# Feed-forward hidden blocks are turned to feature-major by 16-bit DMA transposes instead of TensorE, with the scheduling of that work moved

A Trainium2 kernel in Tile, reviewed for correctness before it was run.

## The reference

~~~python
import jax, jax.numpy as jnp
from jax import lax
import numpy as np
D_MODEL = 2048
BATCH = 1
SEQ = 256
DEPTH = 1
MEM_LEN = 256
NORM_EPS = 1e-6
D_FF = 5632
ATTN_HEADS = 16
ATTN_KV_HEADS = 4
ATTN_GROUP = ATTN_HEADS // ATTN_KV_HEADS
HEAD_DIM = 64
WINDOW = 128
BLOCK = 128
ATTN_WIDTH = ATTN_HEADS * HEAD_DIM
KV_WIDTH = ATTN_KV_HEADS * HEAD_DIM
RWKV_HEADS = 16
RWKV_HEAD_SIZE = 64
RWKV_WIDTH = RWKV_HEADS * RWKV_HEAD_SIZE
DECAY_RANK = 64
AAA_RANK = 64
GATE_RANK = 160
GN_EPS = 64e-5
RWKV_COLS = 3 * RWKV_WIDTH + DECAY_RANK + AAA_RANK + GATE_RANK
GATE_COLS = 2 * D_MODEL
IN_COLS = ATTN_WIDTH + 2 * KV_WIDTH + RWKV_COLS + GATE_COLS
CROSS_HEADS = 4
CROSS_HEAD_DIM = 128
CROSS_WIDTH = CROSS_HEADS * CROSS_HEAD_DIM
NEG_INF = -1e30
kernel_name = "hybrid_swa_sink_rwkv7_gated_macaron"
def rms_norm(x, g):
    xf = x.astype(jnp.float32)
    y = xf * lax.rsqrt(jnp.mean(xf * xf, axis=-1, keepdims=True) + NORM_EPS)
    return (y * g.astype(jnp.float32)).astype(x.dtype)
def swiglu(h, w_gate, w_up, w_down):
    return (jax.nn.silu(h @ w_gate) * (h @ w_up)) @ w_down
def token_shift(p, mu):
    p_prev = jnp.pad(p, ((0, 0), (1, 0), (0, 0)))[:, :-1]
    return p + (p_prev - p) * mu
def sliding_window_attention(q, k, v, sinks):
    B, T = q.shape[0], q.shape[1]
    nb = T // BLOCK
    qb = q.reshape(B, nb, BLOCK, ATTN_KV_HEADS, ATTN_GROUP, HEAD_DIM)
    def band(t):
        cur = t.reshape(B, nb, BLOCK, ATTN_KV_HEADS, HEAD_DIM)
        prev = jnp.concatenate([jnp.zeros_like(cur[:, :1]), cur[:, :-1]], axis=1)
        return jnp.concatenate([prev, cur], axis=2)
    kb, vb = band(k), band(v)
    s = jnp.einsum('bnqhgd,bnkhd->bnhgqk', qb, kb).astype(jnp.float32) * (HEAD_DIM ** -0.5)
    qi = jnp.arange(BLOCK)[:, None]
    ki = jnp.arange(2 * BLOCK)[None, :]
    dist = qi + BLOCK - ki
    blk = jnp.arange(nb)[:, None, None]
    valid = (dist >= 0) & (dist < WINDOW) & (blk * BLOCK + ki - BLOCK >= 0)
    s = jnp.where(valid[None, :, None, None], s, NEG_INF)
    sink = sinks.astype(jnp.float32).reshape(1, 1, ATTN_KV_HEADS, ATTN_GROUP, 1, 1)
    m = jnp.maximum(jnp.max(s, axis=-1, keepdims=True), sink)
    e = jnp.exp(s - m)
    p = e / (jnp.sum(e, axis=-1, keepdims=True) + jnp.exp(sink - m))
    o = jnp.einsum('bnhgqk,bnkhd->bnqhgd', p.astype(v.dtype), vb)
    return o.reshape(B, T, ATTN_WIDTH)
def rwkv7_scan(r, w, k, v, a, b):
    B, T, H, N = r.shape
    def step(S, inp):
        r_t, w_t, k_t, v_t, a_t, b_t = inp
        sa = jnp.einsum('bhij,bhj->bhi', S, a_t)
        S = S * w_t[:, :, None, :] + sa[..., None] * b_t[:, :, None, :] + v_t[..., None] * k_t[:, :, None, :]
        return S, jnp.einsum('bhij,bhj->bhi', S, r_t)
    xs = tuple(jnp.moveaxis(t, 1, 0) for t in (r, w, k, v, a, b))
    _, ys = lax.scan(step, jnp.zeros((B, H, N, N), jnp.float32), xs)
    return jnp.moveaxis(ys, 0, 1)
def rwkv7_time_mix(p, mu, w0, w2, a0, a2, g2, k_k, k_a, r_k, ln_w, ln_b):
    B, T = p.shape[0], p.shape[1]
    f32 = jnp.float32
    xs = token_shift(p, mu).astype(f32)
    c = np.cumsum([RWKV_WIDTH, RWKV_WIDTH, RWKV_WIDTH, DECAY_RANK, AAA_RANK]).tolist()
    r, k, v, xw, xa, xg = jnp.split(xs, c, axis=-1)
    w_log = -jax.nn.softplus(-(w0.astype(f32) + jnp.tanh(xw) @ w2.astype(f32))) - 0.5
    a = jax.nn.sigmoid(a0.astype(f32) + xa @ a2.astype(f32))
    g = jax.nn.sigmoid(xg) @ g2.astype(f32)
    hs = lambda t: t.reshape(B, T, RWKV_HEADS, RWKV_HEAD_SIZE)
    r, k, v, a, decay = hs(r), hs(k), hs(v), hs(a), hs(jnp.exp(-jnp.exp(w_log)))
    k_k, k_a, r_k = k_k.astype(f32), k_a.astype(f32), r_k.astype(f32)
    kk = k * k_k
    kk = kk / jnp.maximum(jnp.sqrt(jnp.sum(kk * kk, axis=-1, keepdims=True)), 1e-12)
    k = k * (1.0 + (a - 1.0) * k_a)
    y = rwkv7_scan(r, decay, k, v, -kk, kk * a)
    mean = jnp.mean(y, axis=-1, keepdims=True)
    var = jnp.mean(jnp.square(y - mean), axis=-1, keepdims=True)
    y = ((y - mean) * lax.rsqrt(var + GN_EPS)).reshape(B, T, RWKV_WIDTH)
    y = y * ln_w.astype(f32) + ln_b.astype(f32)
    bonus = jnp.sum(r * k * r_k, axis=-1, keepdims=True) * v
    y = (y + bonus.reshape(B, T, RWKV_WIDTH)) * g
    return y.astype(p.dtype)
def gated_parallel_mixer(x, norm_g, w_in, sinks, mu, w0, w2, a0, a2, g2, k_k, k_a, r_k,
                         ln_w, ln_b, w_proj_attn, w_proj_rwkv, w_out):
    h = rms_norm(x, norm_g)
    p = h @ w_in
    c = np.cumsum([ATTN_WIDTH, KV_WIDTH, KV_WIDTH, RWKV_COLS]).tolist()
    q, k, v, p_rwkv, gates = jnp.split(p, c, axis=-1)
    y_attn = sliding_window_attention(q, k, v, sinks)
    y_rwkv = rwkv7_time_mix(p_rwkv, mu, w0, w2, a0, a2, g2, k_k, k_a, r_k, ln_w, ln_b)
    gate_attn, gate_rwkv = jnp.split(jax.nn.sigmoid(gates), 2, axis=-1)
    merged = gate_attn * (y_attn @ w_proj_attn) + gate_rwkv * (y_rwkv @ w_proj_rwkv)
    return x + merged @ w_out
def memory_cross_attention(x, mem, norm_g, mem_norm_g, w_q, w_kv, w_o):
    B, T = x.shape[0], x.shape[1]
    h = rms_norm(x, norm_g)
    mn = rms_norm(mem, mem_norm_g)
    q = (h @ w_q).reshape(B, T, CROSS_HEADS, CROSS_HEAD_DIM)
    km, vm = jnp.split(mn @ w_kv, 2, axis=-1)
    km = km.reshape(B, -1, CROSS_HEADS, CROSS_HEAD_DIM)
    vm = vm.reshape(B, -1, CROSS_HEADS, CROSS_HEAD_DIM)
    s = jnp.einsum('bthd,bmhd->bhtm', q, km).astype(jnp.float32) * (CROSS_HEAD_DIM ** -0.5)
    pr = jax.nn.softmax(s, axis=-1).astype(vm.dtype)
    o = jnp.einsum('bhtm,bmhd->bthd', pr, vm).reshape(B, T, CROSS_WIDTH)
    return x + o @ w_o
def setup_inputs(seed: int = 0) -> dict:
    key = jax.random.key(seed)
    ks = iter(jax.random.split(key, 40))
    L = DEPTH
    nrm = lambda shape, scale: jax.random.normal(next(ks), shape, jnp.float32) * scale
    gain = lambda shape: 1.0 + nrm(shape, 0.02)
    return {
        "x": nrm((BATCH, SEQ, D_MODEL), 1.0),
        "mem": nrm((BATCH, MEM_LEN, D_MODEL), 1.0),
        "ffn1_norm": gain((L, D_MODEL)),
        "ffn1_w_gate": nrm((L, D_MODEL, D_FF), D_MODEL ** -0.5),
        "ffn1_w_up": nrm((L, D_MODEL, D_FF), D_MODEL ** -0.5),
        "ffn1_w_down": nrm((L, D_FF, D_MODEL), D_FF ** -0.5),
        "mix_norm": gain((L, D_MODEL)),
        "w_in": nrm((L, D_MODEL, IN_COLS), D_MODEL ** -0.5),
        "attn_sinks": nrm((L, ATTN_HEADS), 0.5),
        "rwkv_mu": jax.random.uniform(next(ks), (L, RWKV_COLS), jnp.float32),
        "rwkv_w0": nrm((L, RWKV_WIDTH), 0.5),
        "rwkv_w2": nrm((L, DECAY_RANK, RWKV_WIDTH), DECAY_RANK ** -0.5),
        "rwkv_a0": nrm((L, RWKV_WIDTH), 0.1),
        "rwkv_a2": nrm((L, AAA_RANK, RWKV_WIDTH), AAA_RANK ** -0.5),
        "rwkv_g2": nrm((L, GATE_RANK, RWKV_WIDTH), GATE_RANK ** -0.5),
        "rwkv_k_k": 0.85 + nrm((L, RWKV_HEADS, RWKV_HEAD_SIZE), 0.02),
        "rwkv_k_a": gain((L, RWKV_HEADS, RWKV_HEAD_SIZE)),
        "rwkv_r_k": nrm((L, RWKV_HEADS, RWKV_HEAD_SIZE), 0.1),
        "rwkv_ln_w": gain((L, RWKV_WIDTH)),
        "rwkv_ln_b": nrm((L, RWKV_WIDTH), 0.02),
        "w_proj_attn": nrm((L, ATTN_WIDTH, D_MODEL), ATTN_WIDTH ** -0.5),
        "w_proj_rwkv": nrm((L, RWKV_WIDTH, D_MODEL), RWKV_WIDTH ** -0.5),
        "w_out": nrm((L, D_MODEL, D_MODEL), D_MODEL ** -0.5),
        "cross_norm": gain((L, D_MODEL)),
        "mem_norm": gain((L, D_MODEL)),
        "w_cross_q": nrm((L, D_MODEL, CROSS_WIDTH), D_MODEL ** -0.5),
        "w_cross_kv": nrm((L, D_MODEL, 2 * CROSS_WIDTH), D_MODEL ** -0.5),
        "w_cross_o": nrm((L, CROSS_WIDTH, D_MODEL), CROSS_WIDTH ** -0.5),
        "ffn2_norm": gain((L, D_MODEL)),
        "ffn2_w_gate": nrm((L, D_MODEL, D_FF), D_MODEL ** -0.5),
        "ffn2_w_up": nrm((L, D_MODEL, D_FF), D_MODEL ** -0.5),
        "ffn2_w_down": nrm((L, D_FF, D_MODEL), D_FF ** -0.5),
        "final_norm": gain((D_MODEL,)),
    }
def reference(x, mem, ffn1_norm, ffn1_w_gate, ffn1_w_up, ffn1_w_down, mix_norm, w_in, attn_sinks,
              rwkv_mu, rwkv_w0, rwkv_w2, rwkv_a0, rwkv_a2, rwkv_g2, rwkv_k_k, rwkv_k_a, rwkv_r_k,
              rwkv_ln_w, rwkv_ln_b, w_proj_attn, w_proj_rwkv, w_out, cross_norm, mem_norm,
              w_cross_q, w_cross_kv, w_cross_o, ffn2_norm, ffn2_w_gate, ffn2_w_up, ffn2_w_down,
              final_norm):
    for l in range(DEPTH):
        x = x + 0.5 * swiglu(rms_norm(x, ffn1_norm[l]), ffn1_w_gate[l], ffn1_w_up[l], ffn1_w_down[l])
        x = gated_parallel_mixer(x, mix_norm[l], w_in[l], attn_sinks[l], rwkv_mu[l], rwkv_w0[l],
                                 rwkv_w2[l], rwkv_a0[l], rwkv_a2[l], rwkv_g2[l], rwkv_k_k[l],
                                 rwkv_k_a[l], rwkv_r_k[l], rwkv_ln_w[l], rwkv_ln_b[l],
                                 w_proj_attn[l], w_proj_rwkv[l], w_out[l])
        x = memory_cross_attention(x, mem, cross_norm[l], mem_norm[l], w_cross_q[l],
                                   w_cross_kv[l], w_cross_o[l])
        x = x + 0.5 * swiglu(rms_norm(x, ffn2_norm[l]), ffn2_w_gate[l], ffn2_w_up[l], ffn2_w_down[l])
    return rms_norm(x, final_norm)
_drawn_inputs = setup_inputs
def setup_inputs(seed=0):
    import zlib
    import numpy as np
    out = dict(_drawn_inputs(seed))
    spreads = {}
    factors = {'ffn1_norm': 5.793,
     'mix_norm': 4.503,
     'attn_sinks': 64.0,
     'rwkv_a0': 4.258,
     'rwkv_k_k': 64.0,
     'rwkv_k_a': 8.0,
     'rwkv_ln_w': 64.0,
     'rwkv_ln_b': 64.0,
     'cross_norm': 26.254,
     'mem_norm': 27.13,
     'ffn2_norm': 50.414,
     'final_norm': 7.539,
     'rwkv_w0': 4.789,
     'rwkv_w2': 4.912}
    for name, (base, spread) in spreads.items():
        noise = np.random.default_rng([zlib.crc32(name.encode()), seed]).standard_normal(out[name].shape)
        drawn = base * np.exp(spread * noise) if base else spread * noise
        out[name] = __import__('jax').numpy.asarray(drawn.astype(out[name].dtype))
    for name, factor in factors.items():
        out[name] = (out[name] * factor).astype(out[name].dtype)
    return out
~~~

## The kernel before

This version passed the check below.

Parts that the change does not touch are left out, as marked.

~~~python
from contextlib import ExitStack
import concourse.bass as bass
import concourse.tile as tile
from concourse import mybir
from concourse._compat import with_exitstack
F32 = mybir.dt.float32
F32R = mybir.dt.float32r
AF = mybir.ActivationFunctionType
ALU = mybir.AluOpType
AX = mybir.AxisListType
PSUM = bass.MemoryType.PSUM
DRAM = bass.MemoryType.DRAM
P = 128
T = 256
D = 2048
DFF = 5632
KD = D // P
EPS = 1e-6
GN_EPS = 64e-5
NEG = -1e30
DECAY = 0.6065306597126334
ATTN_W, KV_W, RW = 1024, 256, 1024
C_RW = ATTN_W + 2 * KV_W
C_GATE = C_RW + 3360
KU, KT = 2, 4
UP, DOWN = 2.0**40, 2.0**-40
GROUPS = ((0, 4), (4, 4), (8, 3))
N4 = 23
AHEAD, LOADED = 2, 4
SEVEN, SEVEN_DOWN = (0, 2, 4), ((2, 4, 6), (2, 4))
SEVEN_2, STAGED = (0, 2, 3, 4), (3,)
STAGE_AT = [266 + 2 * n for n in range(10)]
class Act:
    def __init__(self, hi, lo, per):
        self.parts, self.per, self.done = (hi, lo), per, set()
    def at(self, part, c, n=None):
        t, i = self.parts[part][c // self.per], c % self.per
        return t[:, i, :] if n is None else t[:, i : i + n, :]
class Interleave:
    def __init__(self):
        self.groups, self.seen = {}, set()
    def group(self, name, limit):
        self.groups[name] = (limit, [])
    def spawn(self, name, steps):
        self.groups[name][1].append(steps)
    def tick(self):
        for limit, queue in self.groups.values():
            for steps in queue[:limit]:
                if next(steps, self) is self:
                    queue.remove(steps)
    def until(self, met):
        for _ in range(10000):
            if met():
# ... lines 54 to 56 left out
    def drain(self):
        self.until(lambda: not any(q for _, q in self.groups.values()))
def feed_forward_plan(wg, wu, wd, last):
    for j0, nj in GROUPS:
        for j in range(j0, j0 + nj):
            if j == 0:
                for w in (wg, wu):
                    yield w, 0, KD, 0, 512
            else:
                yield (wg, wu), 0, KD, (j * 512, j * 512), SEVEN_2 if last else SEVEN
        yield (wd, wd), 4 * j0, 4 * nj, (0, 512), SEVEN_DOWN[nj < 4]
        if last and (j0, nj) == GROUPS[-1]:
            for n in (2, 3):
                yield wd, 4 * j0, 4 * nj, n * 512, 512
        else:
            yield (wd, wd), 4 * j0, 4 * nj, (1024, 1536), SEVEN_DOWN[1]
def weight_plan(a):
    w = {n: v[0] for n, v in a.items() if n in _INS}
# ... lines 75 to 100 left out
    yield None
    yield from feed_forward_plan(w["ffn2_w_gate"], w["ffn2_w_up"], w["ffn2_w_down"], True)
@with_exitstack
def decoder_layer(ctx: ExitStack, tc: tile.TileContext, a: dict, out: bass.AP):
    nc = tc.nc
    act, dve, pool, pe = nc.scalar, nc.vector, nc.gpsimd, nc.tensor
    cpool = ctx.enter_context(tc.tile_pool(name="const", bufs=1))
    xtp = ctx.enter_context(tc.tile_pool(name="xt", bufs=1))
    wp = ctx.enter_context(tc.tile_pool(name="w", bufs=3))
    stat = ctx.enter_context(tc.tile_pool(name="stat", bufs=3))
    ps = ctx.enter_context(tc.tile_pool(name="ps", bufs=3, space=PSUM))
    dram = ctx.enter_context(tc.tile_pool(name="dram", bufs=1, space=DRAM))
    bg = Interleave()
    bg.group("const", 1)
    bg.group("feat", 1)
    bg.group("attn", 2)
    bg.group("ew", 1)
# ... lines 118 to 123 left out
    def acc():
        return ps.tile([P, 512], F32, tag="acc", name="acc")
    def mm():
        return ps.tile([P, 512], F32, tag="mm", name="mm")
    def tr():
        return ps.tile([P, 512], F32, tag="tr", name="tr", bufs=2)
    def wait_for(name):
        while name not in bg.seen:
            yield
    def idle(n):
        for _ in range(n):
            yield
    def later_by(n, steps):
        yield from idle(n)
        yield from steps
    ones = cpool.tile([P, P], F32, name="ones")
    pool.memset(ones[:], 1.0)
    idle_bank = mm()
    for _ in range(9):
        pe.matmul(idle_bank[:, :P], ones[:], ones[:], start=True, stop=True)
    def select(out, in_, pattern, op, fill, base, mult):
        pool.affine_select(
# ... lines 146 to 148 left out
    ident = cpool.tile([P, P], F32, name="ident")
    select(ident[:], ones[:], [[-1, P]], ALU.is_equal, 0.0, 0, 1)
    cpool.tile([P, P], F32, name="shift")
    def mixer_constants(sp):
        abias = sp.tile([P, 2, P], F32, name="abias")
# ... lines 154 to 156 left out
        keep = sp.tile([P, 2, P], F32, name="keep")
        ups = keep[:, 0, :]
        pool.memset(ups, UP)
        mask3 = sp.tile([P, 3, P], F32, name="mask3")
# ... lines 161 to 163 left out
        sp.tile([P, P], F32, name="pad")
        bdup = sp.tile([P, P], F32, name="bdup")
        center = sp.tile([P, P], F32, name="center")
        bdones = sp.tile([P, P], F32, name="bdones")
        bdmean = sp.tile([P, P], F32, name="bdmean")
# ... lines 169 to 180 left out
        for v in (bdones, bdmean):
            r = sp.tile([P, P], F32R, name="ones_r" + str(len(ones_r)))
            act.copy(r[:], v[:])
            ones_r.append(r)
        return abias, mask3, bdup, center, bdones, ones_r, keep
    sinks = cpool.tile([P, 16], F32, name="sinks")
    cols = cpool.tile([P, 163], F32, name="cols")
    cpool.tile([P, P], F32, name="pad")
# ... lines 189 to 191 left out
    nk_k = cpool.tile([P, 8], F32, name="nk_k")
    ok_a = cpool.tile([P, 8], F32, name="ok_a")
    def late_vectors():
        while "pow" not in at:
            yield
        with tc.issue_after(at["pow"].ins):
            pool.dma_start(sinks[:], a["attn_sinks"].broadcast_to([P, 16]))
            pool.dma_start(cols[:, KD:], a["cols"][:, KD:])
        yield from idle(12)
        dve.tensor_scalar(nk_k[:], k_k, -1.0, None, ALU.mult)
        dve.tensor_scalar(ok_a[:], k_a, -1.0, 1.0, ALU.mult, ALU.add)
    gneps = cpool.tile([P, 1], F32, name="gneps")
    pool.memset(gneps[:], GN_EPS)
    nhalf = cpool.tile([P, 2], F32, name="nhalf")
    pool.memset(nhalf[:], -0.5)
    junk_t = cpool.tile([P, 512], mybir.dt.bfloat16, name="junk")
    W1 = [a[f"ffn1_w_{e}"] for e in ("gate", "up")]
    plan, units, items, ends, staged = [], [], [], [], {}
    for entry in weight_plan(a):
# ... lines 211 to 214 left out
        w, k0, nk, c0, n = entry
        if not isinstance(w, tuple):
            for k in range(k0, k0 + nk, KU):
                items.append(((len(units),), False))
# ... lines 219 to 230 left out
    sums_d = dram.tile([len(staged), P, 4, 512], F32, name="sums")
    at = {"item": 0, "product": 0, "pool": None}
    def tile_of(w, k, m, c0, n):
        if w.tensor is not W1[0].tensor and w.tensor is not W1[1].tensor:
            rows = slice(k * P, (k + m) * P)
            return w[rows, c0 : c0 + n].rearrange("(a p) n -> p a n", p=P)
# ... lines 237 to 239 left out
    def load(u, pieces=None):
        if u >= len(units) or u in raws:
            return
        w, k, c0, n = units[u]
        wide = at["pool"] is not None and (u < ends[0] or u >= ends[1] + LOADED)
        m = 2 if wide else 1
        if wide:
            raw = at["pool"].tile([P, m * KU, n], F32, tag="raw2", name="raw2", bufs=4)
        else:
            raw = wp.tile([P, KU, n], F32, tag="raw", name="raw", bufs=4)
        for i in range(m):
            raws[u + i] = raw[:, i * KU : (i + 1) * KU, :]
        if u in first_unused:
            second = u + 1 in first_unused
            pieces = [(slice(1, 2), nc.sync)] + [(slice(2 + second, 4), nc.sync)]
            if not second:
                pieces = ((slice(1, 4), nc.sync),)
        elif u + 1 in first_unused and wide:
            pieces = ((slice(0, 2), nc.sync), (slice(3, 4), nc.sync))
        for i, queue in pieces or ((slice(0, m * KU), nc.sync),):
            queue.dma_start(raw[:, i], tile_of(w, k + i.start, i.stop - i.start, c0, n))
    def load_rest(u, c, m=KU):
        w, k, c0, n = units[u]
        nc.sync.dma_start(
            raws[u + c // KU][:, c % KU : c % KU + m], tile_of(w, k + c, m, c0, n)
        )
    def load_sums(i):
        if i not in staged or i in summed:
            return
        summed[i] = [
            wp.tile([P, KU, 512], F32, tag="raw", name="raw", bufs=4) for _ in range(2)
        ]
        for e, t in enumerate(summed[i]):
            nc.sync.dma_start(t[:], sums_d[staged[i], :, KU * e : KU * e + KU, :])
    def stage(t4, i, n):
        while at["item"] < STAGE_AT[n]:
            yield
        t = t4("su", (P, KU, 512)), t4("sg", (P, KU, 512))
        for e, v in zip(t, items[i][0][::-1]):
            w, k, c0, _ = units[v]
            nc.sync.dma_start(e[:], tile_of(w, k, KU, c0, 512))
        yield from idle(4)
        u0, u1, g0, g1 = (e[:, c] for e in t for c in range(KU))
        with tc.issue_after(at["lo"].ins):
# ... lines 284 to 286 left out
        with tc.issue_after(at["lo"].ins):
            dve.tensor_tensor(u1, u1, g0, ALU.subtract)
            dve.tensor_tensor(g1, g1, u1, ALU.subtract)
        yield from idle(8)
        for c, e in enumerate(t):
            nc.sync.dma_start(sums_d[n, :, KU * c : KU * c + KU, :], e[:])
    def split_unit(u, rows=slice(0, KU)):
        n, raw = units[u][3], raws[u]
        hi = wp.tile([P, KU, n], F32R, tag="hi", name="hi")
        lo = wp.tile([P, KU, n], F32R, tag="lo", name="lo")
        for s in (slice(0, 1), slice(1, 2)) if u < AHEAD else (rows,):
            at["hi"] = act.copy(hi[:, s], raw[:, s])
            at["lo"] = dve.tensor_tensor(lo[:, s], raw[:, s], f32(hi[:, s]), ALU.subtract)
        return hi, lo
    def two_parts(v, e):
        sp = at["pool"]
        hi = sp.tile([P, KU, 512], F32R, tag="thi" + e, name="thi")
        lo = sp.tile([P, KU, 512], F32R, tag="tlo" + e, name="tlo")
        act.copy(hi[:], v[:])
        dve.tensor_tensor(lo[:], v[:], f32(hi[:]), ALU.subtract)
        return hi, lo
    def divide(i):
# ... lines 309 to 314 left out
        g, u = which
        if not seven:
            parts[i] = split_unit(g), split_unit(u)
            return
        t = summed.get(i)
        if t is None:
            rg, ru = raws[g], raws[u]
            t = [wp.tile([P, KU, 512], F32, tag="raw", name="raw", bufs=4) for _ in range(2)]
# ... lines 323 to 328 left out
    def next_item():
        i = at["item"]
        at["item"] += 1
        u = items[i][0][0]
        for v in range(u, u + (2 * LOADED if at["pool"] is not None else LOADED)):
            load(v)
        divide(i)
# ... lines 336 to 346 left out
    def product(x: Act, w, skew=False, bank=acc):
# ... lines 348 to 350 left out
        o = [bank() for _ in range(2)]
        skewed = range(nk - AHEAD * KU - KU, nk, KU) if skew else range(nk, nk)
        for k in range(0, nk - KU * len(skewed), KU):
            bg.until(lambda: all(k + i in x.done for i in range(KU)))
            u = next_item()
            for t in range(2):
# ... lines 357 to 375 left out
    def combinations(sp, x: Act, seven, name, ready=lambda: True, early=True, n=0):
        pairs = [q for q in range(max(seven) + 1) if early or q in seven]
        n = n or sum(4 if q in seven else 2 for q in pairs)
        parts = [sp.tile([P, n, P], F32R, tag=name + e, name=name + e) for e in ("hi", "lo")]
        c = {"parts": parts, "at": {}, "done": False, "seven": seven, "early": early}
        def work():
            o = 0
            while not ready():
                yield
            for q in pairs:
                while not {2 * q, 2 * q + 1} <= x.done:
                    yield
                t = wp.tile([P, KU, 512], F32, tag="raw", name="raw", bufs=4)
# ... lines 389 to 395 left out
                if q in seven:
# ... lines 397 to 400 left out
                    dve.tensor_tensor(f[:, 3], v[:, 1, 0], f[:, 1], ALU.subtract)
                else:
                    n = 2
                    dve.tensor_tensor(f[:, :2], v[:, :, 0], v[:, :, 1], ALU.subtract)
                yield
                s = slice(o, o + n)
                with tc.issue_after(at["hi"].ins):
                    act.copy(parts[0][:, s], f[:, :n])
                yield
                with tc.issue_after(at["lo"].ins):
# ... lines 411 to 413 left out
                yield
            c["done"] = True
        bg.spawn("mem", work())
        return c
    def product_pair(x: Act, c, w, first, middle, out, onto=()):
# ... lines 419 to 427 left out
        def add(to, x_, w_, last=False):
            if to not in b:
                b[to] = rings.get(to, tr)()
            times(b[to][:], x_, w_, to not in begun, last, skip_group_check=True)
            begun.add(to)
        def of_x(t, k):
            bg.until(lambda: k in x.done)
            return [x.at(p, k)[:, t * P : (t + 1) * P] for p in range(2)]
        def of_c(q, i):
# ... lines 437 to 439 left out
        for q in range(nk // KU):
            k = KU * q
            if q in seven:
                bg.until(lambda: c["done"] and (q > min(seven) or not bg.groups["feat"][1]))
                g, u, s = next_item()
                end = q == max(seven)
                ta, tb = s
                for i, (to, x_, w_) in enumerate((
                    ("p7", of_c(q, 2), of_w(ta, 0)), ("p6", of_c(q, 1), of_w(ta, 1)),
                    ("p1", of_x(0, k), of_w(g, 0)), ("p2", of_x(0, k + 1), of_w(g, 1)),
                    ("p3", of_c(q, 3), of_w(u, 1)), ("p4", of_x(1, k + 1), of_w(tb, 1)),
                    ("p5", of_c(q, 0), of_w(tb, 0)),
                )):
                    add(to, x_, w_, end and to in ("p1", "p5", "p6", "p7"))
                    if i % 2:
                        bg.tick()
                    if end and to == "p1":
                        first(b)
                if end:
                    middle(b)
                continue
            g, u = next_item()
            early, last = q < max(seven), q == nk // KU - 1
            for to, t, wt in (("p2", 0, g), ("p4", 1, g), ("p3", 0, u), ("p5", 1, u)):
                less = to == "p3" and early and c["early"]
                if to == "p5" and early and not c["early"]:
                    to = "q"
                for i in range(KU):
                    add(
                        to, of_c(q, i) if less else of_x(t, k + i), of_w(wt, i),
                        last and i == KU - 1,
                    )
                if last:
                    out(b, to)
                bg.tick()
    def sums_of(sp):
        return (sp.tile([P, 512], F32, tag="u", name="u", bufs=2) for _ in range(2))
    def gate_and_up(sp, x: Act, c, r, w):
        hb = sp.tile([P, 2, 512], F32, tag="hb", name="hb", bufs=2)
        u2, u3 = sums_of(sp)
        def first(b):
            act.copy(hb[:, 0], b["p1"][:])
        def middle(b):
            dve.tensor_tensor(u2[:], b["p6"][:], hb[:, 0], ALU.add)
            dve.tensor_tensor(u3[:], b["p7"][:], u2[:], ALU.add)
            dve.tensor_tensor(u2[:], b["p5"][:], u2[:], ALU.add)
            while c["next"]:
                bg.spawn("feat", c["next"].pop())
        def out(b, to):
            t = int(to in ("p4", "p5"))
            if to in ("p2", "p4"):
                dve.tensor_tensor(hb[:, t], b[to][:], u3[:] if t else hb[:, 0], ALU.add)
                act.activation(hb[:, t], hb[:, t], AF.Silu, scale=r[t])
            else:
                v = u3 if t else u2
                dve.tensor_tensor(v[:], b[to][:], v[:], ALU.add)
                dve.scalar_tensor_tensor(hb[:, t], v[:], r[t], hb[:, t], ALU.mult, ALU.mult)
        product_pair(x, c, w, first, middle, out)
        return hb
    def down(h: Act, c, w, xs):
        (x00, x01), (x10, x11) = xs
        def half(x_, v, y):
            dve.scalar_tensor_tensor(x_, v, 0.5, y, ALU.mult, ALU.add)
        def first(b):
            act.activation(x00, b["p1"][:], AF.Copy, scale=0.5)
        def middle(b):
            half(x01, b["p6"][:], x00)
            half(x10, b["p7"][:], x01)
            half(x01, b["p5"][:], x01)
            half(x11, b["q"][:], x10)
        def out(b, to):
            x_ = xs[int(to in ("p4", "p5"))][int(to in ("p3", "p5"))]
            half(x_, b[to][:], x_)
        product_pair(
            h, c, w, first, middle, out, (("p2", x00), ("p4", x10), ("p3", x01), ("q", x11))
        )
    def feat(tok, cols):
        b = tr()
        for i, col in enumerate(cols):
            for t in range(2):
                o = (2 * i + t) * P
                pe.transpose(b[:, o : o + P], tok[:, t, col : col + P], ident[:])
        return b[:].rearrange("p (c t) -> p c t", c=2)
    def split(x: Act, c, n, src):
        act.copy(x.at(0, c, n), src)
        dve.tensor_tensor(x.at(1, c, n), src, f32(x.at(0, c, n)), ALU.subtract)
        x.done |= set(range(c, c + n))
    class Norm:
        def __init__(self, gain, x=None):
            self.gain = gain
            self.r = None
            self.ss = stat.tile([P, 2, 4], F32, tag="ss", name="ss")
            self.x = x or Act(
                [xtp.tile([P, KD, T], F32R, tag="xhi", name="xhi")],
                [xtp.tile([P, KD, T], F32R, tag="xlo", name="xlo")], KD,
            )
        def begin(self, turned):
            x, g = self.x, [self.gain[:, c : c + 1] for c in range(2)]
            def low(c):
                dve.scalar_tensor_tensor(
                    x.at(1, c), turned[:, c], g[c], f32(x.at(0, c)), ALU.mult, ALU.subtract
                )
            raw = raws[0]
            hi = wp.tile([P, KU, 512], F32R, tag="hi", name="hi")
            lo = wp.tile([P, KU, 512], F32R, tag="lo", name="lo")
            dve.tensor_scalar(x.at(0, 0), turned[:, 0], g[0], None, ALU.mult)
            act.copy(hi[:, 0], raw[:, 0])
            begun = dve.tensor_tensor(lo[:, 0], raw[:, 0], f32(hi[:, 0]), ALU.subtract)
            act.activation(x.at(0, 1), turned[:, 1], AF.Copy, scale=g[1])
            with tc.issue_after(begun.ins):
                low(0)
                low(1)
            at["hi"] = act.copy(hi[:, 1], raw[:, 1])
            at["lo"] = dve.tensor_tensor(lo[:, 1], raw[:, 1], f32(hi[:, 1]), ALU.subtract)
            parts[0] = hi, lo
            x.done |= {0, 1}
        def features(self, n, src=None, turned=None):
            if src is None:
                banks = [turned[:, 2 * h : 2 * h + 2, :] for h in range(2)]
            else:
                banks = [feat(src, [2 * h * P, (2 * h + 1) * P]) for h in range(2)]
            for h, b in enumerate(banks):
                for j in range(2):
                    c = 4 * n + 2 * h + j
# ... lines 564 to 572 left out
                yield
        def squares(self, n, src):
            with tc.issue_after(self.last.ins):
                for t in range(2):
                    act.activation(
                        junk_t[:], src[:, t, :], AF.Square, accum_out=self.ss[:, t, n : n + 1]
                    )
            if n == 3:
                yield
                self.r = rstd(self.ss[:])
        def block(self, n, src):
            yield from self.features(n, src)
            yield from self.squares(n, src)
    def rstd(ss):
        n = ss.shape[1]
        m = stat.tile([P, n], F32, tag="ms", name="ms")
        dve.tensor_reduce(m[:], ss, AX.X, ALU.add)
        dve.tensor_scalar(m[:], m[:], 1.0 / D, EPS, ALU.mult, ALU.add)
        r = stat.tile([P, n], F32, tag="rs", name="rs")
        at["pow"] = pool.tensor_tensor(r[:], m[:], nhalf[:, :n], ALU.pow)
        return [r[:, t : t + 1] for t in range(n)]
    def feed_forward(sp, x, norm: Norm, wg, wu, wd, done, begin_last=lambda: None, last=False):
        if last:
            for tag, shape, dt, bufs in (
                ("hhi", [P, 16, T], F32R, 1), ("hlo", [P, 16, T], F32R, 1),
                ("hb", [P, 2, 512], F32, 2), ("thia", [P, KU, 512], F32R, 1),
                ("tloa", [P, KU, 512], F32R, 1), ("thib", [P, KU, 512], F32R, 1),
                ("tlob", [P, KU, 512], F32R, 1),
            ):
                sp.tile(shape, dt, tag=tag, name=tag, bufs=bufs)
        begun = at["item"]
        c = combinations(
            sp, norm.x, SEVEN_2 if last else SEVEN, "c",
            lambda: at["item"] > begun + (4 if last else 7) and not (last and norm.r is None),
        )
        c["next"] = []
        for gi, (j0, nj) in enumerate(GROUPS):
            h = Act(
                [sp.tile([P, 16, T], F32R, tag="hhi", name="hhi")],
                [sp.tile([P, 16, T], F32R, tag="hlo", name="hlo")], 16,
            )
            ch = combinations(sp, h, SEVEN_DOWN[nj < 4], "d", early=False, n=12)
            def transposed(hb, c):
                banks = [feat(hb, [2 * q * P, (2 * q + 1) * P]) for q in range(2)]
                for q, b in enumerate(banks):
                    split(h, c + 2 * q, 2, b)
                    yield
            for j in range(j0, j0 + nj):
                if j > 0:
                    hb = gate_and_up(sp, norm.x, c, norm.r, wg)
                    c["next"].append(transposed(hb, 4 * (j - j0)))
                    continue
                pg = product(norm.x, wg)
                hb = sp.tile([P, 2, 512], F32, tag="hb", name="hb", bufs=2)
                if last:
                    for t in range(2):
                        act.activation(hb[:, t, :], pg[t][:], AF.Silu, scale=norm.r[t])
                pu = product(norm.x, wu, bank=acc if last else mm)
                bg.until(lambda: norm.r is not None)
                for t in range(2):
                    if not last:
                        act.activation(hb[:, t, :], pg[t][:], AF.Silu, scale=norm.r[t])
                    dve.scalar_tensor_tensor(
                        hb[:, t, :], pu[t][:], norm.r[t], hb[:, t, :], ALU.mult, ALU.mult
                    )
                c["next"].append(transposed(hb, 0))
            end = gi == len(GROUPS) - 1
            bg.spawn("feat", c["next"].pop())
            if end:
                begin_last()
            def col(t, n):
                return x[:, t, n * 512 : (n + 1) * 512]
            for n in (0, 2):
                if last and end and n:
                    whole = [(t, slice(0, 512)) for t in range(2)]
                    parts_ = [(t, slice(c, c + 256)) for t in range(2) for c in (0, 256)]
                    pieces = {2: whole, 3: parts_}
                    for m in (n, n + 1):
                        pd = product(h, wd, skew=m == 3)
                        for t, cs in pieces[m]:
                            dve.scalar_tensor_tensor(
                                col(t, m)[:, cs], pd[t][:, cs], 0.5, col(t, m)[:, cs],
                                ALU.mult, ALU.add,
                            )
                            done(m, t, cs)
                    continue
                down(h, ch, wd, [[col(t, n + i) for i in range(2)] for t in range(2)])
                if end:
                    done(n)
                    done(n + 1)
    def blk(d, n):
        return d[:, n * 512 : (n + 1) * 512].rearrange("(t p) n -> p t n", p=P)
    W = {n: a[n][0] for n in _INS}
    x1d = dram.tile([T, D], F32, name="x1d")
    x3d = dram.tile([T, D], F32, name="x3d")
    md = dram.tile([T, D], F32, name="md")
    grd = dram.tile([T, D], F32, name="grd")
    ld = dram.tile([P, 32, P], F32, name="ld")
    xd = dram.tile([4, 32, 32, 32], F32, name="xd")
    def aligned(sp):
        return sp.tile([P, 16], F32, name="shift")
    with tc.tile_pool(name="f1", bufs=1, reuse_waits="tile") as sp:
        aligned(sp)
        at["pool"] = sp
        x = sp.tile([P, 2, D], F32, name="x")
# ... lines 678 to 680 left out
        turned = f32(sp.tile([P, KD, T], F32R, tag="hlo", name="hlo")[:])
        def chunks(c, n):
            nc.sync.dma_start(turned[:, c : c + n], a["x_t"][:, c : c + n])
        act.dma_start(cols[:, :KD], a["cols"][:, :KD])
        act.copy(junk_t[:, :P], ones[:])
        chunks(0, 1)
        load(0, [(slice(0, 1), nc.sync)])
        chunks(1, 1)
        load_rest(0, 1, 1)
# ... lines 690 to 692 left out
        chunks(4, 2)
        load(2, [(slice(0, 2), nc.sync)])
        chunks(6, 2)
        load_rest(2, 2)
# ... lines 697 to 699 left out
        load(6)
        n1.begin(turned)
        def tokens(n):
            while at["item"] < 7 + n:
                yield
            with tc.issue_after(at["hi"].ins):
                act.dma_start(col(n), blk(W["x"], n))
            while at["item"] < 10 + n:
                yield
            n1.last = at["hi"]
# ... lines 710 to 712 left out
        for n in range(4):
            bg.spawn("feat", n1.features(n, None, turned[:, 4 * n : 4 * n + 4]))
        bg.spawn("const", late_vectors())
        hold = {}
        def done1(n):
            if n == 0:
                hold["n"] = Norm(g_mix)
            pool.dma_start(blk(x1d, n), col(n))
            bg.spawn("feat", hold["n"].block(n, col(n)))
        feed_forward(sp, x, n1, W["ffn1_w_gate"], W["ffn1_w_up"], W["ffn1_w_down"], done1)
        n2 = hold["n"]
        bg.drain()
        at["pool"] = None
    with tc.tile_pool(name="mx", bufs=1, reuse_waits="tile") as sp:
        aligned(sp)
        abias, mask3, bdup, center, bdones, (bdones_r, bdmean), keep = mixer_constants(sp)
        def t4(name, shape=(P, 4, T), dt=F32):
            return sp.tile(list(shape), dt, tag="t4", name=name, bufs=N4)
        for i, n in staged.items():
            bg.spawn("stage", stage(t4, i, n))
        def act_tiles(name, n):
            return Act(
                [t4(name + "hi", dt=F32R) for _ in range(n)],
                [t4(name + "lo", dt=F32R) for _ in range(n)], 4,
            )
        def scaled(pb, r, n=512):
# ... lines 739 to 743 left out
        def halves_of(v, hi, lo):
            act.copy(hi, v)
            dve.tensor_tensor(lo, v, f32(hi), ALU.subtract)
            return hi, lo
        def head_sums(ones_, v):
# ... lines 749 to 751 left out
            return b
        def to_features(tok, dst, name):
            banks = [feat(tok, C4[q : q + 2]) for q in (0, 2)]
            for q, b in zip((0, 2), banks):
                at["features"] = act.copy(dst[:, q : q + 2, :], b)
            yield
            bg.seen.add(name)
        qt = []
        for h in range(2):
            tok = scaled(product(n2.x, W["w_in"]), n2.r)
            qt.append(t4("qt"))
            bg.spawn("feat", to_features(tok, qt[h], "q"))
        kd = t4("kd")
        vt = t4("vt", (P, 2, KV_W))
        pb = product(n2.x, W["w_in"])
        tok = t4("tok", (P, 2, 512))
        for t in range(2):
# ... lines 769 to 775 left out
            act.activation(vt[:, t, :], pb[t][:, KV_W : 2 * KV_W], AF.Copy, scale=n2.r[t])
        bg.spawn("feat", to_features(tok, kd, "kv"))
        ya = act_tiles("ya", 2)
        sink4 = sinks[:].rearrange("p (k c e) -> p k e c", k=4, c=2)
        def attend(kv):
            yield from wait_for("kv")
            if kv == 0:
                with tc.issue_after(at["features"].ins):
                    act.activation(junk_t[:, :1], ones[:, :1], AF.Exp)
            yield from idle(5 * (kv == 1))
            s, b = [], []
            for qb, bank in enumerate((tr, mm)):
                w, tq = P * (qb + 1), slice(qb * P, qb * P + P)
                both = t4("s", (P, 2, 2, T))
                if qb == 0:
                    both = both[:].rearrange("p a b c -> p (a b c)")
                    pt = [both[:, 4 * P :].rearrange("p (k i q) -> p k i q", k=1, i=4)]
                    both = both[:, : 4 * P].rearrange("p (e c w) -> p e c w", e=2, c=2)
                s.append(both)
                b.append([bank() for _ in range(2)])
                for c in range(2):
                    for e in range(2):
                        r = slice(64 * e, 64 * e + 64)
                        pe.matmul(
                            b[qb][e][:, c * w : (c + 1) * w], qt[kv // 2][r, 2 * (kv % 2) + c, tq],
                            kd[r, kv, :w], start=True, stop=True,
                        )
            for qb in range(2):
# ... lines 804 to 814 left out
            m, nm, es, den = (
                stat.tile([P, 2, 4], F32, tag=name, name=name) for name in ("m", "nm", "es", "den")
            )
            pieces = ((0, 1), (1, 2)) if True else ((0, 2),)
            for q0, q1 in pieces:
                q, n = slice(q0, q1), q1 - q0
# ... lines 821 to 829 left out
            for q0, q1 in pieces:
                act.activation(es[:, q0:q1], es[:, q0:q1], AF.Exp)
                for qb in range(q0, q1):
                    for i in range(4):
# ... lines 834 to 836 left out
                        )
            yield from idle(2)
            for q0, q1 in pieces:
                q = slice(q0, q1)
                dve.tensor_tensor(den[:, q], den[:, q], es[:, q], ALU.add)
                dve.reciprocal(den[:, q], den[:, q])
                for qb in range(q0, q1):
                    for i in range(4):
                        dve.tensor_scalar(
                            s3[qb][:, i], s3[qb][:, i], den[:, qb, i : i + 1], None, ALU.mult
                        )
            yield from idle(5 if kv == 0 else 3)
            pt.append(t4("pt", (P, 2, 4, P)))
            for qb in range(2):
                for kb in range(qb + 1):
                    t_ = tr()
                    for i in range(4):
# ... lines 854 to 856 left out
                        )
                    act.copy(pt[qb][:, kb], t_[:].rearrange("p (i q) -> p i q", i=4))
                yield
            yield
# ... lines 861 to 873 left out
            )
            act.copy(hi, o4)
            dve.tensor_tensor(lo, o4, f32(hi), ALU.subtract)
            ya.done |= {2 * kv, 2 * kv + 1}
# ... lines 878 to 881 left out
        def shifted(tok, cols, mus, outs, name):
            banks = [feat(tok, cols[q : q + 2]) for q in range(0, len(cols), 2)]
            ps_ = []
            for b in banks:
                p = sp.tile([P, 2, T + 1], F32, tag="p", name="p", bufs=2)
                ps_.append(p)
                pool.memset(p[:, :, 0:1], 0.0)
                n = min(2, len(cols) - 2 * len(ps_) + 2)
                act.copy(p[:, :n, 1:], b[:, :n])
            for q, p in zip(range(0, len(cols), 2), ps_):
                n = len(cols[q : q + 2])
                yield
                d = sp.tile([P, 2, T], F32, tag="d", name="d", bufs=2)
# ... lines 895 to 902 left out
        def columns(cols, n, mus, outs, name):
            tok = scaled(product(n2.x, W["w_in"]), n2.r, n)
            bg.spawn("feat", shifted(tok, cols, mus, outs, name))
        def columns4(tile_, m0, name):
            columns(C4, 512, [m0 + i for i in range(4)], [tile_[:, i, :] for i in range(4)], name)
        def halves(x):
            return x[:].rearrange("p c (b t) -> p (c b) t", b=2)
        xwa = sp.tile([P, T], F32, name="xwa")
        xg = sp.tile([P, 2, T], F32, tag="yq", name="xg", bufs=3)
# ... lines 912 to 916 left out
        def decay_and_rate():
# ... lines 918 to 946 left out
            for h in range(2):
# ... lines 948 to 954 left out
                mid = stat.tile([P, 8], F32, tag="mid", name="mid")
# ... lines 956 to 959 left out
                dec.append(stat.tile([P, 4], F32, tag="dec", name="dec"))
# ... lines 961 to 965 left out
                e0.append(stat.tile([P, 8], F32, tag="e0", name="e0"))
# ... lines 967 to 974 left out
        xr = sp.tile([P, 3, T], F32R, name="xr")
        xgh, xgl, xgs = (xr[:, i, :] for i in range(3))
        quarter = [slice(32 * i, 32 * i + 32) for i in range(4)]
        def gate_parts():
# ... lines 979 to 987 left out
            hi = sp.tile([P, 2 * T], F32R, tag="sq", name="xsh", bufs=1)
# ... lines 989 to 1156 left out
        def small(name, tag="sm", bufs=6):
            return sp.tile([P, 2, P], F32, tag=tag, name=name, bufs=bufs)
# ... lines 1159 to 1180 left out
        def pairs(h, q):
# ... lines 1182 to 1184 left out
            y = yq[h, q] = sp.tile([P, 2, T], F32, tag="yq", name="yq", bufs=3)
# ... lines 1186 to 1191 left out
            for c in range(2):
# ... lines 1193 to 1223 left out
                nt = sp.tile([P, 4, P], F32, tag="nt", name="nt", bufs=2)
# ... lines 1225 to 1242 left out
                if c == 0:
# ... lines 1244 to 1248 left out
                    bk = sp.tile([P, 4, P], F32, tag="bk", name="bk", bufs=2)
# ... lines 1250 to 1299 left out
        def finish(h, i):
# ... lines 1301 to 1306 left out
            g2 = sp.tile([P, 2, 2 * P], F32, tag="yq", name="g2", bufs=3)
# ... lines 1308 to 1311 left out
            sq = sp.tile([P, 2 * T], F32, tag="sq", name="sq", bufs=1)
# ... lines 1313 to 1319 left out
            gh = sp.tile([P, 2, 2 * P], F32R, tag="d", name="gh", bufs=2)
# ... lines 1321 to 1323 left out
            gl = sp.tile([P, 2 * P], F32R, tag="gl", name="gl", bufs=1)
# ... lines 1325 to 1406 left out
        SC = 128.0**-0.5
        def look_up(t):
# ... lines 1409 to 1411 left out
            m = stat.tile([P, 4], F32, tag="m", name="m")
            nm = stat.tile([P, 4], F32, tag="nm", name="nm")
            den = stat.tile([P, 4], F32, tag="den", name="den")
# ... lines 1415 to 1466 left out
    with tc.tile_pool(name="f2", bufs=1, reuse_waits="tile") as sp:
        room = aligned(sp)
        at["pool"] = sp
        x = sp.tile([P, 2, D], F32, name="x")
# ... lines 1471 to 1473 left out
        def gain():
            for n in range(4):
                if n % 2 == 0:
                    fins.append(wp.tile([P, KU, 512], F32, tag="raw", name="raw", bufs=4))
# ... lines 1478 to 1510 left out
        for t in range(2):
            m, r = (stat.tile([P, 1], F32, tag=e, name=e) for e in ("ms", "rs"))
# ... lines 1513 to 1527 left out
_INS = [
# ... lines 1529 to 1534 left out
def kernel(**inputs):
# ... lines 1536 to 1564 left out
    for name, v in given.items():
        v = _np.ascontiguousarray(v)
        arrays[f"in_{name}_dram"] = v
        args[name] = nc.dram_tensor(
            f"in_{name}_dram", v.shape, mybir.dt.from_np(v.dtype), kind="ExternalInput"
        ).ap()
    out = nc.dram_tensor("out_0_dram", (1, T, D), F32, kind="ExternalOutput").ap()
# ... lines 1572 to 1576 left out
~~~

## The change

The product of gate and up has to go from token-major to feature-major before the down projection. The change takes most of these transposes off TensorE: each fp32 block is separated into low and high 16-bit planes, the planes go through the hardware DMA transpose, and the halves are interleaved again before the hi/lo split. The `hb` tile itself serves as the transposes' destination and the existing `u` buffers stage the planes, so no SBUF is added. The last block of each group keeps the TensorE path, and the turning starts when the next `gate_and_up` begins.

~~~diff
--- before.py
+++ after.py
@@ -4,8 +4,9 @@
 from concourse import mybir
 from concourse._compat import with_exitstack
 F32 = mybir.dt.float32
 F32R = mybir.dt.float32r
+U16 = mybir.dt.uint16
 AF = mybir.ActivationFunctionType
 ALU = mybir.AluOpType
 AX = mybir.AxisListType
 PSUM = bass.MemoryType.PSUM
@@ -475,17 +476,20 @@
     def sums_of(sp):
         return (sp.tile([P, 512], F32, tag="u", name="u", bufs=2) for _ in range(2))
     def gate_and_up(sp, x: Act, c, r, w):
         hb = sp.tile([P, 2, 512], F32, tag="hb", name="hb", bufs=2)
-        u2, u3 = sums_of(sp)
+        u2, u3 = None, None
+        while c["next"]:
+            bg.spawn("feat", c["next"].pop())
         def first(b):
             act.copy(hb[:, 0], b["p1"][:])
         def middle(b):
+            nonlocal u2, u3
+            bg.until(lambda: not bg.groups["feat"][1])
+            u2, u3 = sums_of(sp)
             dve.tensor_tensor(u2[:], b["p6"][:], hb[:, 0], ALU.add)
             dve.tensor_tensor(u3[:], b["p7"][:], u2[:], ALU.add)
             dve.tensor_tensor(u2[:], b["p5"][:], u2[:], ALU.add)
-            while c["next"]:
-                bg.spawn("feat", c["next"].pop())
         def out(b, to):
             t = int(to in ("p4", "p5"))
             if to in ("p2", "p4"):
                 dve.tensor_tensor(hb[:, t], b[to][:], u3[:] if t else hb[:, 0], ALU.add)
@@ -611,17 +615,35 @@
                 [sp.tile([P, 16, T], F32R, tag="hhi", name="hhi")],
                 [sp.tile([P, 16, T], F32R, tag="hlo", name="hlo")], 16,
             )
             ch = combinations(sp, h, SEVEN_DOWN[nj < 4], "d", early=False, n=12)
+            def turned(hb, c):
+                both = hb[:].rearrange("p t n -> p (t n)")
+                src = both.bitcast(U16).rearrange("p (t n e) -> p e t n", t=2, e=2)
+                dst = both.bitcast(U16).rearrange("p (e t c k) -> p e t c k", e=2, t=2, c=4)
+                for e, u in enumerate(sums_of(sp)):
+                    u = u[:].bitcast(U16).rearrange("p (t n) -> p t n", t=2)
+                    act.copy(u, src[:, e])
+                    yield from idle(2)
+                    for t in range(2):
+                        nc.sync.dma_start(dst[:, e, t], u[:, t], transpose=True)
+                yield from idle(4)
+                for q, u in enumerate(sums_of(sp)):
+                    v = u[:].bitcast(U16).rearrange("p (c t k e) -> p e t c k", c=2, t=2, e=2)
+                    for e in range(2):
+                        act.copy(v[:, e], dst[:, e, :, 2 * q : 2 * q + 2])
+                    split(h, c + 2 * q, 2, u[:].rearrange("p (c t) -> p c t", c=2))
+                    yield
             def transposed(hb, c):
                 banks = [feat(hb, [2 * q * P, (2 * q + 1) * P]) for q in range(2)]
                 for q, b in enumerate(banks):
                     split(h, c + 2 * q, 2, b)
                     yield
             for j in range(j0, j0 + nj):
                 if j > 0:
                     hb = gate_and_up(sp, norm.x, c, norm.r, wg)
-                    c["next"].append(transposed(hb, 4 * (j - j0)))
+                    turn = transposed if j == j0 + nj - 1 else turned
+                    c["next"].append(turn(hb, 4 * (j - j0)))
                     continue
                 pg = product(norm.x, wg)
                 hb = sp.tile([P, 2, 512], F32, tag="hb", name="hb", bufs=2)
                 if last:
@@ -634,9 +656,9 @@
                         act.activation(hb[:, t, :], pg[t][:], AF.Silu, scale=norm.r[t])
                     dve.scalar_tensor_tensor(
                         hb[:, t, :], pu[t][:], norm.r[t], hb[:, t, :], ALU.mult, ALU.mult
                     )
-                c["next"].append(transposed(hb, 0))
+                c["next"].append(turned(hb, 0))
             end = gi == len(GROUPS) - 1
             bg.spawn("feat", c["next"].pop())
             if end:
                 begin_last()
~~~

## The check

The check is the build for the chip, then a run in the instruction-level simulator with its race detector on. The run must end, and the outputs must be finite and agree with the reference within bounds. The ways it can end:

A. it passes
B. a data race: two accesses to the same memory (SBUF, PSUM or DRAM) that nothing orders, a PSUM bank conflict among them
C. a semaphore race: a wait that different increments can meet, or an increment or clear that is not ordered with a wait and can change what the wait sees
D. deadlock or hang: instructions wait on each other for ever, whether the build finds the cycle, the simulator stops, or the run times out
E. NaN or inf turns up in an output or on the way
F. wrong values: finite, but they differ from the reference by more than the check allows
G. a read of memory that was never written or still holds another tile's data, or an access out of bounds
H. the build refuses the kernel: no space, an operand or instruction that the hardware rules do not allow, or a check of the builder such as low-precision accumulation
I. the chip stops the program with an error

## The review, before the run

**Least trusted: `turned`, in-place use of `hb`.** `src` and `dst` are two views of the same 2048 uint16 elements per partition.

- `src` is `"p (t n e) -> p e t n"`, so plane `e` of block `t` sits at `1024*t + 2*n + e`.
- `dst` is `"p (e t c k) -> p e t c k"`, so transposed plane `e` fills `1024*e` to `1024*e + 1023`.

The loop over `e` does copy, idle, then both DMAs, before it moves to the next plane.

1. `e=0`: `act.copy(u, src[:, 0])` saves the low halves of both token blocks.
2. `e=0`: `nc.sync.dma_start(dst[:, 0, t], u[:, t], transpose=True)` for `t=0,1` overwrites elements 0..1023. That is all of `hb[:, 0, :]`, high halves included.
3. `e=1`: `act.copy(u, src[:, 1])` reads elements 1, 3, ..., 1023 for `t=0`. These now hold transposed low halves.

Tile orders step 3 after step 2 as a true read-after-write, so this is no race. It reliably reads the wrong bytes. Block `t=1` (elements 1025..2047) is still intact when it is read. The second plane would have to be copied out before the first pair of DMAs is issued.

**What the wrong bytes become.** For tokens 0..127, each rebuilt fp32 has the low mantissa bits of some other element as its sign, exponent and top mantissa. Those bits are close to uniform, so about 1 in 256 values has exponent 255. One block has 128 × 512 = 65536 such values, so about 256 are inf or NaN, and many others are near 1e30. `split` subtracts `hi` from the source, so inf gives NaN in `lo`. The down matmuls sum over features, so nearly every row of the first token block becomes non-finite. `turned` handles j = 0,1,2, 4,5,6 and 8,9 in each feed-forward. This already strikes in ffn1, and everything after it inherits the damage.

**DMA transpose legality.** The Trainium skill's page "DMA: Bandwidth & Descriptors" asks for HWDGE, an SBUF destination, 2-byte elements, a partition count that is a multiple of 16 and 32-byte alignment. The sync queue, uint16, 128 partitions and offsets in steps of 1024 bytes fit. The 3-D output `[128, 4, 128]` for a `[128, 512]` source, and a bitcast that changes element size, are not confirmed by code shown. They leave some chance of a build refusal.

**uint16 through ScalarE.** It computes in fp32, so integers up to 65535 survive the copies exactly. Safe.

**Interleaving back.** `v` is `"p (c t k e) -> p e t c k"` with 2·2·128·2 = 1024 elements. `v[:, e]` and `dst[:, e, :, 2*q : 2*q + 2]` are both `[P, 2, 2, 128]`, and both planes are written before `split`. Shapes are safe.

**`u` slots (bufs=2).** The lazy `sums_of` takes one tile per trip, four per `turned`. The third and fourth wait for the DMAs that read the first two, which are emitted earlier. `middle` takes `u2, u3` only after `bg.until(lambda: not bg.groups["feat"][1])`, so no cycle over slots appears.

**`hb` slots (bufs=2).** `turned` for block j is spawned at the start of the next `gate_and_up`. The existing wait at `q == min(seven)` (q = 0) drains "feat" before the new `hb` is first written in `first`. Safe.

**Generators.** `c["next"]` holds one entry at a time. Every group's last j uses `transposed`, spawned after the loop as before. `nonlocal u2, u3` names enclosing locals, and `until` ends after a few ticks. No hang seen.

**Sync queue.** Transposes follow already emitted weight loads and wait on earlier ACT copies. Those waits point backwards in program order. Only sync issues transposes in the lines shown, and Tile handles their exclusivity and semaphores.

**PSUM.** The change only removes `tr` banks from use; no new PSUM sharing.

Chances: A 3%, B 2%, C 1%, D 4%, E 67%, F 8%, G 2%, H 12%, I 1%.

Forecast: E.

## The result

The version produced NaN or inf.

~~~text
NonfiniteError: u_543 has 137 nan elements, 0.20904541015625%
~~~

## The repair

A later version passed the same check. Against the failing version:

~~~diff
--- before.py
+++ after.py
@@ -470,28 +470,28 @@
                         to, of_c(q, i) if less else of_x(t, k + i), of_w(wt, i),
                         last and i == KU - 1,
                     )
                 if last:
                     out(b, to)
                 bg.tick()
     def sums_of(sp):
         return (sp.tile([P, 512], F32, tag="u", name="u", bufs=2) for _ in range(2))
     def gate_and_up(sp, x: Act, c, r, w):
-        hb = sp.tile([P, 2, 512], F32, tag="hb", name="hb", bufs=2)
-        u2, u3 = None, None
+        hb, u2, u3 = None, None, None
         while c["next"]:
             bg.spawn("feat", c["next"].pop())
         def first(b):
+            nonlocal hb, u2, u3
+            bg.until(lambda: not bg.groups["feat"][1])
+            hb = sp.tile([P, 2, 512], F32, tag="hb", name="hb", bufs=2)
+            u2, u3 = sums_of(sp)
             act.copy(hb[:, 0], b["p1"][:])
         def middle(b):
-            nonlocal u2, u3
-            bg.until(lambda: not bg.groups["feat"][1])
-            u2, u3 = sums_of(sp)
             dve.tensor_tensor(u2[:], b["p6"][:], hb[:, 0], ALU.add)
             dve.tensor_tensor(u3[:], b["p7"][:], u2[:], ALU.add)
             dve.tensor_tensor(u2[:], b["p5"][:], u2[:], ALU.add)
         def out(b, to):
             t = int(to in ("p4", "p5"))
             if to in ("p2", "p4"):
                 dve.tensor_tensor(hb[:, t], b[to][:], u3[:] if t else hb[:, 0], ALU.add)
                 act.activation(hb[:, t], hb[:, t], AF.Silu, scale=r[t])
             else:
@@ -613,30 +613,32 @@
         for gi, (j0, nj) in enumerate(GROUPS):
             h = Act(
                 [sp.tile([P, 16, T], F32R, tag="hhi", name="hhi")],
                 [sp.tile([P, 16, T], F32R, tag="hlo", name="hlo")], 16,
             )
             ch = combinations(sp, h, SEVEN_DOWN[nj < 4], "d", early=False, n=12)
             def turned(hb, c):
                 both = hb[:].rearrange("p t n -> p (t n)")
                 src = both.bitcast(U16).rearrange("p (t n e) -> p e t n", t=2, e=2)
-                dst = both.bitcast(U16).rearrange("p (e t c k) -> p e t c k", e=2, t=2, c=4)
-                for e, u in enumerate(sums_of(sp)):
-                    u = u[:].bitcast(U16).rearrange("p (t n) -> p t n", t=2)
-                    act.copy(u, src[:, e])
-                    yield from idle(2)
+                us = [sp.tile([P, 2, 512], U16, tag="u", name="uh", bufs=2) for _ in range(2)]
+                for e, u in enumerate(us):
+                    act.copy(u[:], src[:, e])
+                    yield
+                dst = sp.tile([P, 2, 2, 4, P], U16, tag="hb", name="ht", bufs=2)
+                yield
+                for e, u in enumerate(us):
                     for t in range(2):
                         nc.sync.dma_start(dst[:, e, t], u[:, t], transpose=True)
                 yield from idle(4)
                 for q, u in enumerate(sums_of(sp)):
                     v = u[:].bitcast(U16).rearrange("p (c t k e) -> p e t c k", c=2, t=2, e=2)
                     for e in range(2):
-                        act.copy(v[:, e], dst[:, e, :, 2 * q : 2 * q + 2])
+                        act.copy(v[:, e], dst[:, e, :, 2 * q : 2 * q + 2, :])
                     split(h, c + 2 * q, 2, u[:].rearrange("p (c t) -> p c t", c=2))
                     yield
             def transposed(hb, c):
                 banks = [feat(hb, [2 * q * P, (2 * q + 1) * P]) for q in range(2)]
                 for q, b in enumerate(banks):
                     split(h, c + 2 * q, 2, b)
                     yield
             for j in range(j0, j0 + nj):
                 if j > 0:
~~~

## Which parts matter

Each of these was run through the same check:

- only the part of the repair at lines 484 to 488 (from `act.copy(hb[:, 0], b["p1"][:])`) of the failing version: produced NaN or inf, as before
- only the part of the repair at lines 622 to 626 (from `dst = both.bitcast(U16).rearrange("p (e t c k) -> p e t c k", e=2, t=2`) of the failing version: passed the check
- only the part of the repair at lines 633 to 633 (from `act.copy(v[:, e], dst[:, e, :, 2 * q : 2 * q + 2])`) of the failing version: produced NaN or inf, as before

## Why

**The fault.** `turned` uses one tile both as the source of the planes and as the destination of the transposes. `src` and `dst` are views of the same `both = hb[:]`, which is 2048 uint16 elements per partition. Plane `e` of token block `t` lies at element `1024*t + 2*n + e`. The transposed plane `e` is written to elements `1024*e` to `1024*e + 1023`.

The loop `for e, u in enumerate(sums_of(sp)):` finishes one plane before it starts the next:

1. For `e=0`, `act.copy(u, src[:, e])` saves the low halves.
2. For `e=0`, the two `nc.sync.dma_start(dst[:, e, t], u[:, t], transpose=True)` overwrite elements 0..1023. That is all of token block 0, including its high halves, which have not been saved.
3. For `e=1`, the copy reads elements 1, 3, ..., 1023 for block 0 and gets transposed low halves. Block 1, at 1025..2047, is still intact.

The accesses are ordered, so no race is reported. The order itself is wrong.

**The number in the message.** 137 elements at 0.20904541015625 % means 65536 elements, the size of one `u` tile of `[P, 512]` fp32. After the interleave, such a tile holds two feature chunks of both token blocks. Half of its words, 32768, belong to block 0 and carry low mantissa bits in place of sign, exponent and top mantissa.

If those bits are close to uniform, 1 word in 256 has exponent 255, so 128 are expected with a spread of about 11. The observed 137 fits.

A checker that merely misread the raw `e=0` staging plane as fp32 would have seen about 256. The count therefore points to the lost high plane and not to raw bits in an fp32 tile. The `e=1` staging tile, read as fp32, would also give about 128, but only because of the same overwrite. The message does not say which of the two tiles it names.

**The repair.** The part at lines 622 to 626 alone passed. It copies both planes into `us` first, and then transposes into a separate tile, `dst = sp.tile([P, 2, 2, 4, P], U16, tag="hb", name="ht", bufs=2)`. That tile shares the tag "hb" but is not the tile that `src` views, so the transposes no longer write their own source data, and in the code both copies now come before any of the transposes. This cures the fault, because the high halves reach the interleave.

The part also declares the staging and destination tiles as U16. The runs do not separate the three changes. By reading, either the copy order or the separate destination would be enough to save the high halves; neither alone was run.

The part at lines 484 to 488 moves where `hb`, `u2` and `u3` are taken. Alone it still gave NaN or inf, and it was not needed for the pass. The extra `, :` at line 633 selects the same elements and alone changed nothing.

**Not settled.** The evidence does not show which loop trip `u_543` belongs to, nor whether the check fired on a write of the tile or on a read of it.

## On a chip

Yes, by the code alone: the copy of the second plane comes after the DMAs that overwrite it, so a chip that keeps that order would feed NaN and wildly wrong values to the down projection. Nothing shown was run on a chip.

## The review in hindsight

The forecast was right, and the deciding step was writing both views as element ranges and walking the loop: "`e=1`: `act.copy(u, src[:, 1])` reads elements 1, 3, ..., 1023 for `t=0`. These now hold transposed low halves." The estimate of 1 in 256 also holds. Scaled to the half of a `u` tile that is damaged, it predicts 128, against 137 reported.

One detail is loose. "`split` subtracts `hi` from the source, so inf gives NaN in `lo`" puts the NaN partly downstream. A word with exponent 255 is inf only if all its mantissa bits are zero, so nearly all words with exponent 255 are already NaN in `u`, before `split`, and the message names `u_543`.

The open doubts about the transpose's 3-D output and the size-changing bitcast are answered for the build and the simulator. The failing version itself built and ran its transposes on bitcast views before the NaN was reported, and the 622 to 626 part passed with the same 3-D output. That run also supports the claim that the wait on "feat" suffices for the `hb` slots, since it passed without the later allocation of `hb`.

## What to carry to other kernels

When a layout change is done in place, write source and destination as element ranges of the one buffer, and check for each trip that nothing it writes is still to be read as source by a later trip. Dependency tracking orders such accesses but does not make their order right, so a race detector stays silent. When fp32 values are split into 16-bit planes, a low plane that lands in the place of the high plane shows up as NaN in about 1 of 256 damaged words if its bits are close to uniform, and the reported count and percentage can help to tell the size of the buffer and how much of it was hit.
